# A change to a kernel

A Trainium2 kernel in Tile for eight cores. Each change is traced through the code before it is run; then its result is given, and at the end why.

## The inputs

From the reference program:

~~~python
D_MODEL = 1024
BATCH = 1
SEQ = 128
DEPTH = 2
DEC_BATCH = 1
DEC_SEQ = 512
PAST_LEN = 128
GRID_W = 64
FNET_GROUPS = 4
FNET_GDIM = 64
FNET_WIDTH = FNET_GROUPS * FNET_GDIM
RET_HEADS = 6
RET_DK = 64
RET_DV = 64
HG_HEADS = 6
HG_DK = 64
HG_DV = 64
RET_WIDTH = RET_HEADS * RET_DV
HG_WIDTH = HG_HEADS * HG_DV
MIX_WIDTH = FNET_WIDTH + RET_WIDTH + HG_WIDTH
IN_SIZES = (FNET_WIDTH,
            RET_HEADS * RET_DK, RET_HEADS * RET_DK, RET_WIDTH, RET_WIDTH,
            HG_HEADS * HG_DK, HG_HEADS * HG_DK, HG_HEADS * HG_DK, HG_WIDTH, HG_WIDTH)
IN_WIDTH = sum(IN_SIZES)
D_FF = -(-(8 * D_MODEL) // (3 * 256)) * 256
CHUNK = 64
ROPE_BASE = 10000.0
LN_EPS = 1e-5
N_MOD = 6
ALPHA = (2 * DEPTH) ** 0.25
BETA = (8 * DEPTH) ** -0.25
kernel_name = "hybrid_fnet_retnet_hgrn2_diffusion_step"
_drawn_inputs = setup_float32
def setup_float32(seed: int = 0) -> dict:
    key = jax.random.key(0)
    ks = jax.random.split(key, 17)
    f32 = jnp.float32
    def nrm(k, shape, s):
        return s * jax.random.normal(k, shape, f32)
    base_decay = np.log(-np.log(1.0 - 2.0 ** (-5.0 - np.arange(RET_HEADS))))
    return {
        "x_prompt": nrm(ks[0], (BATCH, SEQ, D_MODEL), 1.0),
        "x_sample": nrm(ks[1], (DEC_BATCH, DEC_SEQ, D_MODEL), 1.0),
        "c": nrm(ks[2], (DEC_BATCH, D_MODEL), 1.0),
        "state_ret": nrm(ks[3], (DEC_BATCH, DEPTH, 2, RET_HEADS, RET_DK, RET_DV), 0.5),
        "state_hgrn": nrm(ks[4], (DEC_BATCH, DEPTH, 2, HG_HEADS, HG_DK, HG_DV), 0.5),
        "c_ctx": nrm(ks[5], (D_MODEL,), 1.0),
        "w_mod": nrm(ks[6], (DEPTH, D_MODEL, N_MOD * D_MODEL), 0.5 * D_MODEL ** -0.5),
        "b_mod": nrm(ks[7], (DEPTH, N_MOD * D_MODEL), 0.02),
        "w_in": nrm(ks[8], (DEPTH, D_MODEL, IN_WIDTH), D_MODEL ** -0.5),
        "w_out": nrm(ks[9], (DEPTH, MIX_WIDTH, D_MODEL), BETA * MIX_WIDTH ** -0.5),
        "ret_log_decay": jnp.asarray(base_decay, f32) + nrm(ks[10], (DEPTH, 2, RET_HEADS), 0.05),
        "hg_lower_bound": nrm(ks[11], (2, DEPTH, HG_HEADS * HG_DK), 1.0),
        "ln_g": 1.0 + nrm(ks[12], (DEPTH, 2, D_MODEL), 0.02),
        "ln_b": nrm(ks[13], (DEPTH, 2, D_MODEL), 0.02),
        "w_gate": nrm(ks[14], (DEPTH, D_MODEL, D_FF), D_MODEL ** -0.5),
        "w_up": nrm(ks[15], (DEPTH, D_MODEL, D_FF), D_MODEL ** -0.5),
        "w_down": nrm(ks[16], (DEPTH, D_FF, D_MODEL), BETA * D_FF ** -0.5),
    }
def setup_float32(seed=0):
    import zlib
    import numpy as np
    out = dict(_drawn_inputs(seed))
    spreads = {}
    factors = {'state_ret': 7.103, 'state_hgrn': 169.257}
    for name, (base, spread) in spreads.items():
        noise = np.random.default_rng([zlib.crc32(name.encode()), seed]).standard_normal(out[name].shape)
        drawn = base * np.exp(spread * noise) if base else spread * noise
        out[name] = __import__('jax').numpy.asarray(drawn.astype(out[name].dtype))
    for name, factor in factors.items():
        out[name] = (out[name] * factor).astype(out[name].dtype)
    return out
def setup_inputs():
    return {k: jnp.asarray(v).astype(jnp.bfloat16) for k, v in setup_float32(0).items()}
~~~

## The kernel

This version passes the check below. Parts that the changes do not touch are left out, as marked.

~~~python
import numpy as np
import ml_dtypes
import concourse.bass as bass
from concourse import mybir
BF = mybir.dt.bfloat16
F32 = mybir.dt.float32
U8 = mybir.dt.uint8
AF = mybir.ActivationFunctionType
ALU = mybir.AluOpType
NBF = ml_dtypes.bfloat16
EIGHT = ("core_a", "core_b", "hbm")
ALPHA = float(4.0 ** 0.25)
EPS = 1e-5
CLAMP = -40.0
NL = 7
def input_shard_spec():
    return {
        "w_gate": (None, None, EIGHT),
        "w_up": (None, None, EIGHT),
    }
def _constants():
    c = {}
# ... lines 23 to 59 left out
    ang = np.concatenate([np.tile(inv[:, None] * (pos // 64)[None], (2, 1)), np.tile(inv[:, None] * (pos % 64)[None], (2, 1))], 0)
# ... lines 61 to 78 left out
def kernel(tc, ins, outs):
    nc = tc.nc
    G = [list(range(8))]
    V, S, P, PE = nc.vector, nc.scalar, nc.gpsimd, nc.tensor
# ... lines 83 to 87 left out
    with ExitStack() as es:
# ... lines 89 to 94 left out
        def raw(pool, tag, cols, name):
            return pool.tile([128, cols], BF, name=name, tag=tag)[:, :]
        def k3(a, k):
            return a.rearrange("p (k t) -> p k t", k=k)
        def dbl(name):
            return pp.tile([128, 1024], F32, name=name, tag="pp")
        def sgl(name, dt=F32):
            return sg.tile([128, 512 if dt == F32 else 1024], dt, name=name, tag="sg")
        def mm(out, lhsT, rhs, first, last):
            PE.matmul(out, lhsT, rhs, start=first, stop=last)
        sva = cp.tile([16, 128], BF, name="sva")
        svl = cp.tile([64, 128], BF, name="svl")
        svb = cp.tile([96, 128], BF, name="svb")
        xs = k3(raw(ap, "A", 5760, "xs")[:, 0:5120], 5)
        nc.sync.dma_start(out=sva[0:8, :], in_=ins["c_ctx"][:].rearrange("(k p) -> k p", p=128))
        nc.sync.dma_start(out=sva[8:16, :], in_=ins["c"][0, :].rearrange("(k p) -> k p", p=128))
# ... lines 111 to 113 left out
        def const(name, shape, dt, arr, eng=None):
            tl = cp.tile(shape, dt, name=name)
            npdt = NBF if dt == BF else np.uint8
            src = nc.inline_tensor(np.ascontiguousarray(arr.reshape(128, -1)).astype(npdt), name="ct_" + name)
            dst = tl[:] if len(shape) == 2 else tl[:].rearrange("p a b -> p (a b)") if len(shape) == 3 else tl[:].rearrange("p a b c -> p (a b c)")
            (eng or nc.sync).dma_start(out=dst, in_=src[:, :])
            return tl
        mats = const("mats", [128, 5, 128], BF, con["mats"])
        IDN, CMAT, B1, ONE, ROT = (mats[:, i, :] for i in range(5))
        wmod = [k3(raw(wp, tg, n, f"wm_{tg}")[:, 0:6144], 8) for tg, n in (("gu", 6144), ("wd", 24576))]
        def load_wm(l, lo, hi):
            nt = (hi - lo) // 8
            for h in range(0, nt, 2):
                o = 16 * lo + 128 * h
                nc.sync.dma_start(out=wmod[l][:, :, o:o + 256], in_=ins["w_mod"][l, :, bass.ds(pid * (128 * nt) + 128 * (lo + h), 256)].rearrange("(k p) n -> p k n", p=128))
        load_wm(0, 0, 16)
        lgb = cp.tile([128, 4], BF, name="lgb")
        hl = cp.tile([128, 2], BF, name="hl")
        nc.sync.dma_start(out=svb[:], in_=ins["b_mod"][:, :].rearrange("l (k p) -> (l k) p", p=128))
        def load_win(l, gate=None):
            wt = k3(raw(wp, "wt", 4096, f"wt{l}"), 8)
            wv = wp.tile([128, 8, 192], BF, name=f"wv{l}", tag="wv")
            wu = wp.tile([128, 8, 128], BF, name=f"wu{l}", tag="wu")
# ... lines 137 to 140 left out
            W = ins["w_in"]
            off = {"rq": 256, "rk": 640, "rv": 1024, "rg": 1408, "hq": 1792, "hff": 2176, "hfb": 2560, "hi": 2944, "hg": 3328}
            def ld(dst, base):
                nc.sync.dma_start(out=dst, in_=W[l, :, bass.ds(hd * 64 + base, 64)].rearrange("(k p) n -> p k n", p=128))
# ... lines 145 to 157 left out
        win = [load_win(0)]
        nc.sync.dma_start(out=lgb[:], in_=ins["ret_log_decay"][:, :, bass.ds(hd, 1)].rearrange("l a o -> o (l a)").to_broadcast([128, 4]))
        xo = raw(ap, "hallp", 1024, "xo")[0:80, :]
        nc.sync.dma_start(out=xo[0:16, :], in_=ins["x_prompt"][0, bass.ds(pid * 16, 16), :])
# ... lines 162 to 172 left out
        wdft = cp.tile([128, 64], BF, name="wdft")
# ... lines 174 to 176 left out
        for l in range(2):
            tl = cp.tile([128, 2, 64], BF, name=f"s0_{l}")
# ... lines 179 to 186 left out
        def load_wo(l):
            wo = k3(raw(wp, "wo", 8192, "wo"), 8)
            W = ins["w_out"]
            nc.sync.dma_start(out=wo[0:64, 0:6, :], in_=W[l, 256:640, :].rearrange("(r p) n -> p r n", p=64))
            nc.sync.dma_start(out=wo[64:128, 0:6, :], in_=W[l, 640:1024, :].rearrange("(r p) n -> p r n", p=64))
            nc.sync.dma_start(out=wo[:, 6:8, :], in_=W[l, 0:256, :].rearrange("(h p) n -> p h n", p=128))
            return wo
        def load_gu(l):
            gu = raw(wp, "gu", 6144, "gu")
            wg, wu = k3(gu[:, 0:2816], 8), k3(gu[:, 2816:5632], 8)
            nc.sync.dma_start(out=wg, in_=ins["w_gate"][l].rearrange("(k p) n -> p k n", p=128))
            nc.sync.dma_start(out=wu, in_=ins["w_up"][l].rearrange("(k p) n -> p k n", p=128))
            return wg, wu
        def load_wd(l):
            wd = raw(wp, "wd", 24576, "wd").rearrange("p (f r n) -> p f r n", f=3, r=8)
            src = ins["w_down"][l].rearrange("(r f) n -> f r n", f=352)
            for ft in range(3):
                n = 128 if ft < 2 else 96
                for rr in range(0, 8, 2):
                    nc.sync.dma_start(out=wd[0:n, ft, rr:rr + 2, :], in_=src[ft * 128:ft * 128 + n, rr:rr + 2, :])
            return wd
        epst = cp.tile([128, 1], F32, name="epst")
        V.memset(epst[:], EPS)
        ms = tc.manual_schedule(engines={mybir.EngineType.PE, mybir.EngineType.Activation, mybir.EngineType.DVE})
        ms.__enter__()
        pre = wp.tile([128, 8192], BF, name="pre", tag="wo")[:, :].bitcast(F32)
        it = pre[:, 0:896]
        P.iota(it, [[1, 896]], base=-384, channel_multiplier=-1, allow_small_or_imprecise_dtypes=True)
        dpos, dneg = pre[:, 896:1792], pre[:, 1792:2688]
        deq = cp.tile([128, 896], BF, name="deq")[:, :]
        V.tensor_scalar(dpos, it, 0.0, None, op0=ALU.max)
        V.tensor_scalar(dneg, it, -1.0, 0.0, op0=ALU.mult, op1=ALU.max)
        V.tensor_scalar(deq, it, 0.0, None, op0=ALU.is_equal)
        i512 = pre[0:64, 3584:4096]
        P.iota(i512, [[1, 512]], base=1, channel_multiplier=0, allow_small_or_imprecise_dtypes=True)
        pst = sgl("svT", BF)
        PE.transpose(pst[:, 0:16], sva[:, :], IDN[0:16, 0:16])
        csv = cp.tile([128, 16], F32, name="csv")
        V.tensor_copy(csv[:], pst[:, 0:16])
        svT = cp.tile([128, 64], F32, name="svT")
        bT = cp.tile([128, 2, 48], F32, name="bT")
        def silu_parts(dst, gc, e, shape_l):
            S.activation(e, gc, AF.Exp, scale=-1.0)
            S.activation(e, e, AF.Ln, bias=1.0)
            S.activation(dst, e, AF.Exp, scale=-1.0)
        cc16 = cp.tile([128, 16], F32, name="cc16")
        ce = cp.tile([128, 16], F32, name="ce")
        csg = cp.tile([128, 16], F32, name="csg")
        cT = cp.tile([128, 2, 8], BF, name="cT")
        V.tensor_scalar(cc16[:], csv[:], CLAMP, None, op0=ALU.max)
        silu_parts(csg[:], cc16[:], ce[:], None)
        V.tensor_tensor(cT[:].rearrange("p a k -> p (a k)"), csv[:], csg[:], op=ALU.mult)
        mods = []
        def bias_table():
            pst = sgl("svbT", BF)
            PE.transpose(pst[:, 0:96], svb[:, :], IDN[0:96, 0:96])
            V.tensor_copy(bT[:].rearrange("p l c -> p (l c)"), pst[:, 0:96])
            for o in (8, 32):
                V.tensor_scalar(bT[:, :, o:o + 8], bT[:, :, o:o + 8], 1.0, None, op0=ALU.add)
        def ln_params():
            pst = sgl("svlT", BF)
            PE.transpose(pst[:, 0:64], svl[:, :], IDN[0:64, 0:64])
            V.tensor_copy(svT[:], pst[:, 0:64])
        def mod_send(l, lo, hi):
# ... lines 251 to 255 left out
            mine = cp.tile([128, 2 * nt], F32, name=f"modm{l}_{nt}")
            S.copy(mine[:], ps[:, 0:2 * nt])
            allm = cp.tile([128, 8, 2 * nt], F32, name=f"moda{l}_{nt}")
# ... lines 259 to 262 left out
        def mod_finish(l, lo, hi, allm):
            V.tensor_tensor(mods[l][:, lo:hi, :], allm[:].rearrange("p r (i c) -> p (r i) c", c=2), bT[:, l, lo:hi].rearrange("p (r o) -> p r o", o=1).to_broadcast([128, hi - lo, 2]), op=ALU.add)
        def modulation(l, lo, hi):
            mod_finish(l, lo, hi, mod_send(l, lo, hi))
        def expand(name, src2, tag):
            tl = cp.tile([128, 8, 80], BF, name=name, tag=tag)
            for c, (a, b) in enumerate(((0, 16), (16, 80))):
                S.copy(tl[:, :, a:b], src2(c).to_broadcast([128, 8, b - a]))
            return tl
        def mod_table(l, chunk):
            return expand(f"mt{chunk}_{l}", lambda c: mods[l][:, 8 * chunk:8 * chunk + 8, c:c + 1], f"mt{chunk}")
        def ln_table(base, l, a):
            o = base + 16 * l + 8 * a
            return expand(f"lt{base}{a}_{l}", lambda c: svT[:, o:o + 8].rearrange("p (k o) -> p k o", o=1), f"lt{base}{a}")
        def tables_a(l):
            return dict(g1=mod_table(l, 2), ga=ln_table(0, l, 0), ba=ln_table(32, l, 0), sh2=mod_table(l, 3), sc2=mod_table(l, 4))
        def tables_b(l):
            return dict(g2=mod_table(l, 5), gc=ln_table(0, l, 1), bc=ln_table(32, l, 1))
        mods = [cp.tile([128, 48, 2], F32, name=f"mods{l}") for l in range(2)]
        st = ap.tile([128, 5, 2, 6], F32, name="bnst")
        mv = ap.tile([128, 5, 2], F32, name="bnmv")
        rs5 = ap.tile([128, 2, 5], F32, name="rs5")
        def norm(b):
            V.scalar_tensor_tensor(rs5[:, 1, b:b + 1], mv[:, b, 0:1], -1.0, rs5[:, 0, b:b + 1], op0=ALU.mult, op1=ALU.mult)
            if b in (2, 4):
                V.tensor_scalar(xs[:, b, :], xs[:, b, :], rs5[:, 0, b:b + 1], rs5[:, 1, b:b + 1], op0=ALU.mult, op1=ALU.add)
            else:
                S.activation(xs[:, b, :], xs[:, b, :], AF.Identity, scale=rs5[:, 0, b:b + 1], bias=rs5[:, 1, b:b + 1])
        allm0 = None
        for b in range(5):
            for q in range(2):
                V.bn_stats(st[:, b, q, :], xs[:, b, 512 * q:512 * q + 512])
            V.bn_aggr(mv[:, b, :], st[:, b, :, :].rearrange("p a b -> p (a b)"))
            S.activation(rs5[:, 0, b:b + 1], mv[:, b, 1:2], AF.Ln, bias=epst[:])
            S.activation(rs5[:, 0, b:b + 1], rs5[:, 0, b:b + 1], AF.Exp, scale=-0.5)
            if b > 0:
                norm(b - 1)
# ... lines 300 to 304 left out
        zm = cp.tile([128, 1], F32, name="zm")
        hT0 = k3(raw(ap, "D", 5120, "hT0"), 8)
        for k in range(8):
            ps = sgl("xT", BF)
            for b in range(5):
                PE.transpose(ps[:, 128 * b:128 * b + 128], xs[:, b, 128 * k:128 * k + 128], IDN)
            for c, (a, b) in ((1, (0, 512)), (0, (512, 640))):
                if k in (1, 4, 6):
                    S.activation(hT0[:, k, a:b], ps[:, a:b], AF.Identity, scale=mods[0][:, 8 + k, c:c + 1], bias=mods[0][:, k, c:c + 1])
                else:
                    V.tensor_scalar(hT0[:, k, a:b], ps[:, a:b], mods[0][:, 8 + k, c:c + 1], mods[0][:, k, c:c + 1], op0=ALU.mult, op1=ALU.add)
        V.tensor_scalar(zm[:], mods[0][:, 0:1, 0], 0.0, None, op0=ALU.mult)
        ms.__exit__(None, None, None)
        ip = ap.tile([128, 1], F32, name="ip")
        P.iota(ip[:], [[0, 1]], base=0, channel_multiplier=1, allow_small_or_imprecise_dtypes=True)
        lg = cp.tile([128, 4], F32, name="lg")
        lg5 = cp.tile([128, 4], F32, name="lg5")
        lgn = cp.tile([128, 4], F32, name="lgn")
        lg127 = cp.tile([128, 4], F32, name="lg127")
        T = [cp.tile([128, 896], BF, name=f"T{l}") for l in range(2)]
        XF = [cp.tile([64, 512], BF, name=f"XF{l}") for l in range(2)]
        XB = [cp.tile([64, 512], BF, name=f"XB{l}") for l in range(2)]
        ZT = [cp.tile([128, 2], F32, name=f"Z{l}") for l in range(2)]
        hm = cp.tile([128, 1], F32, name="hm")
        he = cp.tile([128, 2], F32, name="he")
        lb = cp.tile([128, 1], F32, name="lb")
        oml = cp.tile([128, 1], F32, name="oml")
        def decay_tables(l):
            f, b = 2 * l, 2 * l + 1
            if l == 0:
                S.activation(lg[:], lgb[:], AF.Exp, bias=zm[:])
                V.tensor_scalar(lg[:], lg[:], -1.0, None, op0=ALU.mult)
                V.tensor_scalar(lg5[:], lg[:], 513.0, None, op0=ALU.mult)
                V.tensor_scalar(lgn[:], lg[:], -1.0, None, op0=ALU.mult)
                V.tensor_scalar(lg127[:], lg[:], 127.0, None, op0=ALU.mult)
            else:
                V.scalar_tensor_tensor(hm[:], hl[:, 0:1], zm[:], hl[:, 1:2], op0=ALU.add, op1=ALU.max)
                V.tensor_scalar(he[:], hl[:], hm[:], None, op0=ALU.subtract)
                S.activation(he[:], he[:], AF.Exp)
                V.tensor_tensor(hm[:], he[:, 0:1], he[:, 1:2], op=ALU.add)
                V.reciprocal(hm[:], hm[:])
                V.tensor_tensor(lb[:], he[:, 1:2], hm[:], op=ALU.mult)
                V.tensor_tensor(oml[:], he[:, 0:1], hm[:], op=ALU.mult)
            xx = pre[:, 2688:3584]
            V.tensor_scalar(xx, dpos, lg[:, f:f + 1], None, op0=ALU.mult)
            V.scalar_tensor_tensor(xx, dneg, lg[:, b:b + 1], xx, op0=ALU.mult, op1=ALU.add)
            S.activation(T[l][:], xx, AF.Exp)
            P.tensor_tensor(T[l][:], T[l][:], deq, op=ALU.add)
            S.activation(XF[l][:], i512, AF.Exp, scale=lg[0:64, f:f + 1])
            S.activation(XB[l][:], i512, AF.Exp, scale=lgn[0:64, b:b + 1], bias=lg5[0:64, b:b + 1])
            S.activation(ZT[l][:, 0:1], ip[:], AF.Exp, scale=lgn[:, f:f + 1], bias=lg127[:, f:f + 1])
            S.activation(ZT[l][:, 1:2], ip[:], AF.Exp, scale=lg[:, b:b + 1])
        qz = []
        for l in range(NL + 2):
            z = cp.tile([128, 512], BF, name=f"qz{l}")
            P.memset(z[:], 0.0)
            qz.append(z)
        zer = cp.tile([128, 320], BF, name="zer")
        P.memset(zer[:], 0.0)
        ysb = cp.tile([128, 5, 2, 48], BF, name="ysb")
        P.memset(ysb[:], 0.0)
        stsrc = cp.tile([128, 2, 2, 64], BF, name="stsrc")
        def wv_dft(l):
            wt, wv, wu = win[l]
            wuT = k3(raw(ap, "hallp", 1024, "wuT"), 8)
            ps = sgl("wuTp", BF)
            for k in range(8):
                PE.transpose(ps[:, 128 * k:128 * k + 128], wu[:, k, :], IDN)
            S.copy(wuT[:].rearrange("p k t -> p (k t)"), ps[:, :])
            ps = sgl("wyp")
            for k in range(8):
                mm(ps[:, 64 * k:64 * k + 64], wuT[:, k, :], wdft[:, :], True, True)
            S.copy(wv[:, :, 128:192], ps[:, :].rearrange("p (k t) -> p k t", k=8))
        def owner_x():
            ps = sgl("xoT", BF)
            for k in range(8):
                PE.transpose(ps[:, 80 * k:80 * k + 80], xo[:, 128 * k:128 * k + 128], IDN[0:80, 0:80])
            xT = ap.tile([128, 8, 80], BF, name="xT", tag="xr0")
            V.tensor_copy(xT[:], ps[:, 0:640].rearrange("p (k t) -> p k t", k=8))
            return xT
        def keep_warm(src, n, w=512):
            ps = sgl("warm")
            for _ in range(n):
                mm(ps[:, 0:w], IDN, src, True, True)
        xcnt = [0]
        def lnorm(y, fill=0):
            ps, ps2 = sgl("mu"), sgl("ex2")
            sq = k3(raw(rp, "E", 640, "sq"), 8)
            V.tensor_tensor(sq, y, y, op=ALU.mult)
            for k in range(8):
                mm(ps[:, 0:80], ONE, y[:, k, :], k == 0, k == 7)
            yc = k3(raw(rp, "K", 640, "yc"), 8)
            m2 = rp.tile([128, 80], F32, name="m2", tag="m2")
            rstd = rp.tile([128, 80], BF, name="rstd", tag="rstd")
            S.activation(m2[:], ps[:, 0:80], AF.Square)
            V.tensor_tensor(yc, y, ps[:, 0:80].rearrange("p (o t) -> p o t", o=1).to_broadcast([128, 8, 80]), op=ALU.subtract)
            for k in range(8):
                mm(ps2[:, 0:80], ONE, sq[:, k, :], k == 0, k == 7)
            keep_warm(sq.rearrange("p k t -> p (k t)")[:, 0:512], fill)
            V.tensor_tensor(m2[:], ps2[:, 0:80], m2[:], op=ALU.subtract)
            V.tensor_scalar(m2[:], m2[:], 0.0, None, op0=ALU.max)
            S.activation(m2[:], m2[:], AF.Ln, bias=epst[:])
            S.activation(rstd[:], m2[:], AF.Exp, scale=-0.5)
            yn = k3(raw(rp, "K", 640, "yn"), 8)
            V.tensor_tensor(yn, yc, rstd[:].rearrange("p (o t) -> p o t", o=1).to_broadcast([128, 8, 80]), op=ALU.mult)
            return yn
        def prescale(x):
            xa = k3(raw(ap, "sgg", 640, "xa"), 8)
            S.mul(xa, x[:], ALPHA)
            return xa
        def residual(ps, gtab, xa, gt, bt):
            psv = ps[:, :].rearrange("p (h z) -> p h z", h=2)[:, :, 0:320]
            y = raw(rp, "E", 640, "y")
            t = raw(rp, "K", 640, "yt")
            V.tensor_tensor(t.rearrange("p (h z) -> p h z", h=2), psv, gtab[:].rearrange("p (h m) t -> p h (m t)", h=2), op=ALU.mult)
            V.tensor_tensor(k3(y, 8), k3(t, 8), xa, op=ALU.add)
            yn = lnorm(k3(y, 8), 12)
            xcnt[0] += 1
            xn = ap.tile([128, 8, 80], BF, name="xn", tag=f"xr{xcnt[0] % 2}")
            V.tensor_tensor(yn, yn, gt[:], op=ALU.mult)
            V.tensor_tensor(xn[:], yn, bt[:], op=ALU.add)
            return xn
        def modulate_ag(x, sct, sht, name):
            yn = lnorm(x[:], 22)
            h = k3(raw(rp, "E", 640, "hmod"), 8)
            V.tensor_tensor(yn, yn, sct[:], op=ALU.mult)
            V.tensor_tensor(h[:], yn, sht[:], op=ALU.add)
            hb_ = raw(ap, "D", 5120, name + "s")
            hasl = [k3(hb_[:, 2048 * i:2048 * i + 2048], 4) for i in range(2)]
            hap = k3(raw(ap, "hallp", 1024, name + "p"), 8)
            with tc.collective(replica_groups=G, shared_outs=[hasl[0], hasl[1], hap[:]], sems=3) as cc:
                n0 = cc.remote_dma_broadcast_einops(hasl[0], h[:, 0:4, 16:80], remote_sem=cc.sems[0], repeat="R p k t -> S p k (R t)")
                n1 = cc.remote_dma_broadcast_einops(hasl[1], h[:, 4:8, 16:80], remote_sem=cc.sems[1], repeat="R p k t -> S p k (R t)")
                n2 = cc.remote_dma_broadcast_einops(hap[:], h[:, :, 0:16], remote_sem=cc.sems[2], repeat="R p k t -> S p k (R t)")
                cc.wait_inc(cc.sems[0], n0, acquire=[hasl[0]])
                cc.wait_inc(cc.sems[1], n1, acquire=[hasl[1]])
                cc.wait_inc(cc.sems[2], n2, acquire=[hap[:]])
            has = lambda k: hasl[k // 4][:, k % 4, :]
            return has, (lambda k: hap[:, k, :]), (lambda k, b: has(k)[:, 128 * b:128 * b + 128] if b < 4 else hap[:, k, :])
        hsel = (lambda k: hT0[:, k, 0:512]), (lambda k: hT0[:, k, 512:640]), (lambda k, b: hT0[:, k, 128 * b:128 * b + 128])
        def owner_view(tl):
            return tl[:, :, 16:80], tl[:, :, 0:16]
        ta, tb, xT = None, None, None
        for l in range(2):
            wt, wv, wu = win[l]
            hs, hp, hb = hsel
            def load_ffn():
                gu = raw(wp, "gu", 6144, "gu")
                wd = raw(wp, "wd", 24576, "wd").rearrange("p (f r n) -> p f r n", f=3, r=8)
                wg, wup = k3(gu[:, 0:2816], 8), k3(gu[:, 2816:5632], 8)
                if l == 1:
                    S.copy(gu[0:1, 0:5632].rearrange("p (a b) -> p a b", a=2)[:, :, 0:1], hp(0)[0:1, 0:2].rearrange("p (a b) -> p a b", b=1))
                    S.copy(wd[0:1, :, :, :].rearrange("p f r n -> p (f r) n")[:, :, 0:1], hp(0)[0:1, 0:24].rearrange("p (a b) -> p a b", b=1))
# ... lines 458 to 460 left out
                for ft in range(3):
                    n = 128 if ft < 2 else 96
                    for rr in range(8):
                        nc.sync.dma_start(out=wd[0:n, ft, rr:rr + 1, :], in_=src[ft * 128:ft * 128 + n, rr:rr + 1, :])
# ... lines 465 to 468 left out
            def f32t(name, tag=None):
                return raw(ap, tag or name, 1280, name).bitcast(F32)
            def bft(name, tag=None):
                return raw(ap, tag or name, 640, name)
            def proj(tile_i):
                ps = dbl(f"pj{tile_i}")
                for k in range(8):
                    mm(ps[:, 0:512], wt[:, k, 128 * tile_i:128 * tile_i + 128], hs(k), k == 0, k == 7)
                for k in range(8):
                    mm(ps[:, 512:640], wt[:, k, 128 * tile_i:128 * tile_i + 128], hp(k), k == 0, k == 7)
                return ps
            ps = proj(2)
            fc, u, L1 = f32t("fc"), f32t("u"), f32t("L1")
            V.tensor_scalar(fc, ps[:, 0:640], CLAMP, None, op0=ALU.max)
            S.activation(u, fc, AF.Exp, scale=-1.0)
            S.activation(L1, u, AF.Ln, bias=1.0)
            kk = bft("kk")
            if l == 0:
                nlf = bft("nlf", "ta")
                V.tensor_copy(nlf, L1)
            else:
                nlf = bft("nlf", "ta")
                S.activation(u, u, AF.Ln, bias=1.0, scale=lb[:])
                V.tensor_tensor(nlf, L1, u, op=ALU.subtract)
            S.activation(wt[:, :, 192:256], wt[:, :, 128:192], AF.Identity, bias=zm[:])
            ps1 = proj(1)
            V.tensor_tensor(fc, fc, L1, op=ALU.add)
            S.activation(kk, fc, AF.Exp, scale=-1.0)
            if l == 1:
                V.tensor_scalar(kk, kk, oml[:], None, op0=ALU.mult)
            pst = sgl("nlT", BF)
            for b in range(5):
                PE.transpose(pst[:, 128 * b:128 * b + 128], nlf[:, 128 * b:128 * b + 128], IDN)
            nlT = k3(bft("nlT"), 5)
            S.copy(nlT.rearrange("p b c -> p (b c)"), pst[:, 0:640])
            gq, sgm, qq = bft("gq", "tb"), bft("sgm", "tc"), bft("qq")
            e1 = raw(rp, "F", 1280, "e1").bitcast(F32)
            V.tensor_scalar(gq, ps1[:, 0:640], CLAMP, None, op0=ALU.max)
            silu_parts(sgm, gq, e1, None)
            V.tensor_tensor(qq, gq, sgm, op=ALU.mult)
# ... lines 509 to 512 left out
            EXS, INP, INS, EXP, ALLM = (tri[:, i, :] for i in range(5))
            vsb = k3(bft("vsb"), 5)
            box = {}
            def values():
                for b0, nb in ((0, 2), (2, 2), (4, 1)):
                    ps = sgl("vp")
                    for b in range(nb):
                        for k in range(8):
                            mm(ps[:, 192 * b:192 * b + 192], hb(k, b0 + b), wv[:, k, :], k == 0, k == 7)
                    pv = ps[:, 0:192 * nb].rearrange("p (b n) -> p b n", b=nb)
                    S.copy(vsb[:, b0:b0 + nb, :], pv[:, :, 0:128])
                    for cs in range(2):
                        S.copy(ysb[:, b0:b0 + nb, cs, :].rearrange("p b (h x) -> p b h x", h=3)[:, :, 0:3:2, :], pv[:, :, 128 + 32 * cs:160 + 32 * cs].rearrange("p b (h x) -> p b h x", h=2))
            def rope_qk():
                ps = proj(0)
                qk, t1, t2 = bft("qk", "ta"), bft("t1", "tb"), bft("t2", "tc")
                S.copy(qk, ps[:, 0:640])
                ps = dbl("rot")
                mm(ps[:, 0:512], ROT, qk[:, 0:512], True, True)
                mm(ps[:, 512:640], ROT, qk[:, 512:640], True, True)
                P.tensor_tensor(t1, qk, rope[:, 0, :], op=ALU.mult)
                V.tensor_tensor(t2, ps[:, 0:640], rope[:, 1, :], op=ALU.mult)
                box["qr"] = qr = bft("qr")[0:64, :]
                box["kr"] = kr = bft("kr")[0:64, :]
                V.tensor_tensor(qr, t1[0:64, :], t2[0:64, :], op=ALU.add)
                V.tensor_tensor(kr, t1[64:128, :], t2[64:128, :], op=ALU.add)
                box["qs0"] = qs0 = bft("qs0")[:, 0:512]
                P.tensor_tensor(qs0[0:64, :], qr[:, 0:512], XF[l][:], op=ALU.mult)
                P.tensor_tensor(qs0[64:128, :], qr[:, 0:512], XB[l][:], op=ALU.mult)
            def gates():
                ps = proj(3)
                box["gg"] = gg = bft("gg")
                sgg = bft("sgg", "sgg")
                V.tensor_scalar(gg, ps[:, 0:640], CLAMP, None, op0=ALU.max)
                silu_parts(sgg, gg, raw(rp, "F", 1280, "e2").bitcast(F32), None)
                P.tensor_tensor(gg, gg, sgg, op=ALU.mult)
            def ret_scores(jbs):
                qr, kr = box["qr"], box["kr"]
                for jb in jbs:
                    ps = sgl("rs")
                    if jb < 4:
                        mm(ps[:, :], kr[:, 128 * jb:128 * jb + 128], qr[:, 0:512], True, True)
                        V.tensor_tensor(arf[:, 512 * jb:512 * jb + 512], ps[:, :], T[l][:, 384 - 128 * jb:896 - 128 * jb], op=ALU.mult)
                    else:
                        mm(ps[:, 0:128], kr[:, 512:640], qr[:, 512:640], True, True)
                        V.tensor_tensor(arf[:, 2048:2176], ps[:, 0:128], T[l][:, 384:512], op=ALU.mult)
            def ret_out():
                box["o"] = o = dbl("o")
                mm(o[0:64, 0:512], s0[l][:, 0, :], box["qs0"], True, False)
                for jb in range(4):
                    mm(o[0:64, 0:512], vsb[:, jb, 0:64], arf[:, 512 * jb:512 * jb + 512], False, jb == 3)
                mm(o[0:64, 512:640], vsb[:, 4, 0:64], arf[:, 2048:2176], True, True)
            def fnet():
                psF = dbl("F")
                for jb in range(4):
                    for cs in range(2):
                        mm(psF[0:48, 0:512], ysb[:, jb, cs, :], d512[:, jb, cs, :], jb == 0 and cs == 0, jb == 3 and cs == 1)
                for cs in range(2):
                    mm(psF[0:48, 512:640], ysb[:, 4, cs, :], d128[:, cs, :], cs == 0, cs == 1)
                box["fsrc"] = fsrc = raw(ap, "L1", 1280, "fsrc")[0:16, :].rearrange("p (h s t) -> p h s t", h=2, s=8)
                for h in range(2):
                    S.copy(fsrc[:, h, :, 16:80], psF[32 * h:32 * h + 16, 0:512].rearrange("p (s t) -> p s t", s=8))
                    S.copy(fsrc[:, h, :, 0:16], psF[32 * h:32 * h + 16, 512:640].rearrange("p (s t) -> p s t", s=8))
            def level_q(Q, E, s):
                w3 = lambda a: a.rearrange("p (b h s) -> p b h s", h=2, s=s)
                V.tensor_tensor(w3(Q[0:64, :])[:, :, 1, :], w3(qq[0:64, 0:512])[:, :, 1, :], w3(E[0:64, :])[:, :, 1, :], op=ALU.mult)
                V.tensor_tensor(w3(Q[64:128, :])[:, :, 0, :], w3(qq[64:128, 0:512])[:, :, 0, :], w3(E[64:128, :])[:, :, 0, :], op=ALU.mult)
            def lev_a(lev):
                psD = sgl("D")
                for b in range(4):
                    mm(psD[0:64, 128 * b:128 * b + 128], nlT[:, b, 0:64], mfc[:, lev, :], True, True)
                    mm(psD[64:128, 128 * b:128 * b + 128], nlT[:, b, 64:128], mbc[:, lev, :], True, True)
                E = rp.tile([128, 512], BF, name="E", tag="E")
                K = rp.tile([128, 512], BF, name="K", tag="K")
                S.activation(E[:], psD[:, :], AF.Exp)
                (V if lev == 6 else P).tensor_tensor(K[:], kk[:, 0:512], E[:], op=ALU.mult)
                level_q(qz[lev], E, 1 << lev)
                box[lev] = K
            def lev_b(lev):
                K = box[lev]
                psS = sgl("S")
                for b in range(4):
                    mm(psS[:, 128 * b:128 * b + 128], K[:, 128 * b:128 * b + 128], qz[lev][:, 128 * b:128 * b + 128], True, True)
                sv4 = psS[:, :].rearrange("p (b t) -> p b t", b=4)
                if lev == NL - 1:
                    S.copy(ahd, sv4)
                else:
                    V.copy_predicated(ahd, mask[:, lev:lev + 1, :].to_broadcast([128, 4, 128]), sv4)
            def diag():
                psS = sgl("S")
                for b in range(4):
                    mm(psS[:, 128 * b:128 * b + 128], kk[:, 128 * b:128 * b + 128], qq[:, 128 * b:128 * b + 128], True, True)
                V.copy_predicated(ahd, mask[:, NL - 1:NL, :].to_broadcast([128, 4, 128]), psS[:, :].rearrange("p (b t) -> p b t", b=4))
            def lev_a7():
                psD = sgl("D")
                for b in range(4):
                    mm(psD[0:64, 128 * b:128 * b + 128], nlT[:, b, 0:64], EXS if b in (0, 2) else INP, True, True)
                    mm(psD[64:128, 128 * b:128 * b + 128], nlT[:, b, 64:128], EXP if b in (1, 3) else INS, True, True)
                E = rp.tile([128, 512], BF, name="E", tag="E")
                K = rp.tile([128, 512], BF, name="K", tag="K")
                S.activation(E[:], psD[:, :], AF.Exp)
                P.tensor_tensor(K[:], kk[:, 0:512], E[:], op=ALU.mult)
                level_q(qz[7], E, 128)
                box[7] = K
            def lev_b7():
                K = box[7]
                psS = sgl("S")
                for jb in range(4):
                    mm(psS[:, 128 * jb:128 * jb + 128], K[:, 128 * jb:128 * jb + 128], qz[7][:, 128 * (jb ^ 1):128 * (jb ^ 1) + 128], True, True)
                for h in range(2):
                    S.copy(ah[:, 1024 * h + 256 * h + 128:1024 * h + 256 * h + 128 + 768].rearrange("p (j x) -> p j x", x=384)[:, :, 0:128], psS[:, 256 * h:256 * h + 256].rearrange("p (j x) -> p j x", j=2))
            def lev_a8():
                psD = sgl("D")
                for b in range(4):
                    co = slice(128 * b, 128 * b + 128)
                    fw = [(b, EXS if b < 2 else INP)] + ([(1, ALLM)] if b == 0 else [(2, ALLM)] if b == 3 else [])
                    bw = [(b, INS if b < 2 else EXP)] + ([(1, ALLM)] if b == 0 else [(2, ALLM)] if b == 3 else [])
                    for i, (bb, m) in enumerate(fw):
                        mm(psD[0:64, co], nlT[:, bb, 0:64], m, i == 0, i == len(fw) - 1)
                    for i, (bb, m) in enumerate(bw):
                        mm(psD[64:128, co], nlT[:, bb, 64:128], m, i == 0, i == len(bw) - 1)
                E = rp.tile([128, 512], BF, name="E", tag="E")
                K = rp.tile([128, 512], BF, name="K", tag="K")
                S.activation(E[:], psD[:, :], AF.Exp)
                P.tensor_tensor(K[:], kk[:, 0:512], E[:], op=ALU.mult)
                level_q(qz[8], E, 256)
                box[8] = K
            def lev_b8():
                K = box[8]
                for j2 in range(2):
                    i0 = 256 if j2 == 0 else 0
                    psS = sgl("S")
                    for j in range(2):
                        jb = 2 * j2 + j
                        mm(psS[:, 256 * j:256 * j + 256], K[:, 128 * jb:128 * jb + 128], qz[8][:, i0:i0 + 256], True, True)
                    S.copy(ah[:, 1024 * j2:1024 * j2 + 1024].rearrange("p (j i) -> p j i", j=2)[:, :, i0:i0 + 256], psS[:, :].rearrange("p (j i) -> p j i", j=2))
            def initial():
                psD = sgl("D")
                for b in range(4):
                    co = slice(128 * b, 128 * b + 128)
                    fw = [(b, INP)] + [(x, ALLM) for x in range(b)]
                    bw = [(b, INS)] + [(x, ALLM) for x in range(b + 1, 4)]
                    for i, (bb, m) in enumerate(fw):
                        mm(psD[0:64, co], nlT[:, bb, 0:64], m, i == 0, i == len(fw) - 1)
                    for i, (bb, m) in enumerate(bw):
                        mm(psD[64:128, co], nlT[:, bb, 64:128], m, i == 0, i == len(bw) - 1)
                E = rp.tile([128, 512], BF, name="E", tag="E")
                S.activation(E[:], psD[:, :], AF.Exp)
                box["Q0"] = Q = rp.tile([128, 512], BF, name="Q", tag="K")
                V.tensor_tensor(Q[:], qq[:, 0:512], E[:], op=ALU.mult)
            def prompt_decay():
                psD = dbl("Dp")
                for lev in range(8):
                    co = slice(128 * lev, 128 * lev + 128)
                    mm(psD[0:64, co], nlT[:, 4, 0:64], mfc[:, lev, :] if lev < 7 else EXS, True, True)
                    mm(psD[64:128, co], nlT[:, 4, 64:128], mbc[:, lev, :] if lev < 7 else EXP, True, True)
                E = raw(ap, "u", 1280, "Ep")[:, 0:1024]
                S.activation(E, psD[:, :], AF.Exp)
                box["Kp"] = K = raw(ap, "hallp", 1024, "Kp")
                box["Qp"] = Q = aa[:, 4864:5760]
                V.tensor_tensor(k3(Q, 7), hmask[:], qq[:, 512:640].rearrange("p (o t) -> p o t", o=1).to_broadcast([128, 7, 128]), op=ALU.mult)
                P.tensor_tensor(k3(K, 8), k3(E, 8), kk[:, 512:640].rearrange("p (o t) -> p o t", o=1).to_broadcast([128, 8, 128]), op=ALU.mult)
                V.tensor_tensor(Q, Q, E[:, 0:896], op=ALU.mult)
            def prompt_scores():
                K, Q = box["Kp"], box["Qp"]
                psS = dbl("Sp")
                for lev in range(7):
                    mm(psS[:, 128 * lev:128 * lev + 128], K[:, 128 * lev:128 * lev + 128], Q[:, 128 * lev:128 * lev + 128], True, True)
                mm(psS[:, 896:1024], kk[:, 512:640], qq[:, 512:640], True, True)
                S.copy(ahp, psS[:, 768:896])
                for lev in list(range(6)) + [7]:
                    V.copy_predicated(ahp, mask[:, min(lev, 6), :], psS[:, 128 * lev:128 * lev + 128])
            def prompt_states():
                K, kr = box["Kp"], box["kr"]
                pst = sgl("kfT", BF)
                PE.transpose(pst[:, 0:128], K[:, 896:1024], IDN)
                PE.transpose(pst[:, 128:192], kr[:, 512:640], IDN[0:64, 0:64])
                kf = ap.tile([128, 2, 128], BF, name="kf")
                S.copy(kf[:, 1, :], pst[:, 0:128])
                for d in range(2):
                    V.tensor_scalar(kf[:, 0, 64 * d:64 * d + 64], pst[:, 128:192], ZT[l][:, d:d + 1], None, op0=ALU.mult)
                ps = sgl("fst")
                mm(ps[:, 0:64], kf[:, 0, :], vsb[:, 4, 0:64], True, True)
                mm(ps[:, 64:128], kf[:, 1, :], vsb[:, 4, 64:128], True, True)
                S.copy(stsrc[:, l, :, :].rearrange("p a v -> p (a v)"), ps[:, 0:128])
            lev_a(6)
            if l == 0:
                xT = owner_x()
                wv_dft(0)
            values()
            if l == 0:
                decay_tables(0)
                ln_params()
            lev_a(0)
            lev_b(6)
            rope_qk()
            lev_a(1)
            lev_b(0)
            gates()
            if l == 0:
                modulation(0, 16, 48)
                modulation(1, 0, 48)
                decay_tables(1)
            lev_a(2)
            lev_b(1)
            prompt_decay()
            lev_a(3)
            lev_b(2)
            lev_a(4)
            lev_b(3)
            ret_scores((0, 1))
            prompt_scores()
            lev_a(5)
            lev_b(4)
            ret_scores((2, 3, 4))
            lev_a7()
            lev_b(5)
            diag()
            lev_a8()
            lev_b7()
            ret_out()
            initial()
            lev_b8()
            fnet()
            o, gg = box["o"], box["gg"]
            mm(o[64:128, 512:640], vsb[:, 4, 64:128], ahp, True, True)
            mm(o[64:128, 0:512], s0[l][:, 1, :], box["Q0"][:], True, False)
            for jb in range(4):
                mm(o[64:128, 0:512], vsb[:, jb, 64:128], ah[:, 512 * jb:512 * jb + 512], False, jb == 3)
            ob = bft("ob", "tb")
            S.copy(ob, o[:, 0:640])
            oc = dbl("oc")
            mm(oc[:, 0:512], CMAT, ob[:, 0:512], True, True)
            mm(oc[:, 512:640], CMAT, ob[:, 512:640], True, True)
            osq = bft("osq", "tc")
            S.activation(osq, oc[:, 0:640], AF.Square)
            var = dbl("ov")
            mm(var[:, 0:512], B1, osq[:, 0:512], True, True)
            mm(var[:, 512:640], B1, osq[:, 512:640], True, True)
            rst = f32t("rst", "u")
            og = f32t("og", "fc")
            V.tensor_tensor(og, oc[:, 0:640], gg, op=ALU.mult)
            S.activation(rst, var[:, 0:640], AF.Ln, bias=epst[:])
            S.activation(rst, rst, AF.Exp, scale=-0.5)
            msrc = k3(bft("msrc"), 8)
            ms, mp = owner_view(msrc)
            k8 = lambda a: a.rearrange("p (s t) -> p s t", s=8)
            V.tensor_tensor(ms, k8(rst[:, 0:512]), k8(og[:, 0:512]), op=ALU.mult)
            V.tensor_tensor(mp, k8(rst[:, 512:640]), k8(og[:, 512:640]), op=ALU.mult)
            fsrc = box["fsrc"]
            mall = k3(bft("mall", "qr"), 8)
            fall = ap.tile([128, 2, 80], BF, name="fall")
            with tc.collective(replica_groups=G, shared_outs=[mall[:], fall[:]], sems=2) as cc:
# ... lines 766 to 768 left out
                cc.wait_inc(cc.sems[0], n, acquire=[mall[:]])
            keep_warm(osq[:, 0:512], 16)
            prompt_states()
            if l == 0:
# ... lines 773 to 775 left out
            for m in range(8):
                oo = 512 * (m // 4) + 80 * (m % 4)
                for k in [6, 7, 0, 1, 2, 3, 4, 5]:
                    rhs = mall[:, k, :] if k < 6 else fall[:, k - 6, :]
                    mm(ps[:, oo:oo + 80], wo[:, k, 128 * m:128 * m + 128], rhs, k == 6, k == 5)
            keep_warm(mall[:].rearrange("p k t -> p (k t)")[:, 0:480], 6, 480)
            x1 = residual(ps, ta["g1"], prescale(xT), ta["ga"], ta["ba"])
            hs2, hp2, _ = modulate_ag(x1, ta["sc2"], ta["sh2"], "hall")
            if l == 0:
                ta = tables_a(1)
                sh1, sc1 = mod_table(1, 0), mod_table(1, 1)
                win.append(load_win(1, hp2(0)[0:1, :]))
            else:
                stall = k3(raw(wp, "wt", 4096, "stall")[:, 0:2048], 8)
                with tc.collective(replica_groups=G, shared_outs=[stall[:]], sems=1) as cc:
                    n = cc.remote_dma_broadcast_einops(stall[:], stsrc[:].rearrange("p l a v -> p (l a v)"), remote_sem=cc.sems[0], repeat="R p f -> S p R f")
                    cc.wait_inc(cc.sems[0], n, acquire=[stall[:]])
                for ll in range(2):
                    for a in range(2):
                        for d in range(2):
                            nc.sync.dma_start(out=outs[2 + a][0, ll, d, :, :, :].rearrange("h d v -> d h v"), in_=stall[64 * d:64 * d + 64, 0:6, 128 * ll + 64 * a:128 * ll + 64 * a + 64])
            hall3 = [k3(bft(f"hd{i}", tg), 8) for i, tg in enumerate(("nlT", "vsb", "msrc"))]
            hsrc = [k3(bft(f"hs{i}", tg), 8) for i, tg in enumerate(("kk", "qq", "gg"))]
            V.memset(hsrc[2], 0.0)
            for ft in range(3):
                n_ = 128 if ft < 2 else 96
                pg, pu = dbl("pg"), dbl("pu")
                for w, pt in ((wg, pg), (wup, pu)):
# ... lines 804 to 809 left out
                gs = raw(rp, "K", 640, "gs")
                V.tensor_scalar(gc[0:n_, :], pg[0:n_, 0:640], CLAMP, None, op0=ALU.max)
                silu_parts(gs[0:n_, :], gc[0:n_, :], ge[0:n_, :], None)
                V.tensor_tensor(gc[0:n_, :], gc[0:n_, :], pu[0:n_, 0:640], op=ALU.mult)
# ... lines 814 to 824 left out
            for ft in range(3):
                n_ = 128 if ft < 2 else 96
                for m in range(8):
                    oo = 512 * (m // 4) + 80 * (m % 4)
                    for r in range(8):
                        mm(ps[:, oo:oo + 80], wd[0:n_, ft, r, 128 * m:128 * m + 128], hall3[ft][0:n_, r, :], False, ft == 2 and r == 7 and m % 4 == 3)
            keep_warm(hall3[2].rearrange("p k t -> p (k t)")[:, 0:512], 6)
            xT = residual(ps, tb["g2"], prescale(x1), tb["gc"], tb["bc"])
            if l == 0:
# ... lines 834 to 839 left out
        S.copy(xf[:], pst[0:80, :])
        xall = k3(raw(wp, "wo", 8192, "xall")[0:80, :], 8)
        with tc.collective(replica_groups=G, shared_outs=[xall[:]], sems=1) as cc:
            n = cc.remote_dma_broadcast_einops(xall[:], xf[:], remote_sem=cc.sems[0], repeat="R p f -> S p R f")
# ... lines 844 to 847 left out
~~~

## The check

Each version is built for the chip and then run in the instruction-level simulator with its race detector on. The run must end, and the outputs must be finite and agree with the reference within bounds. A version can fail by a data race, a semaphore race, a deadlock, NaN or inf, wrong values, a read of memory that it has not written, or a refusal by the build. The simulator fills memory that was never written with NaN and refuses most reads of bytes that still belong to an earlier tile. Tile gives a tile its slot at its first write; tiles of one tag take their slots in the order in which the code first writes them, while other ready work may be reordered; a deadlock over slots is found when the kernel is built.

## Change 1, to the kernel above

~~~diff
--- before.py
+++ after.py
@@ -401,10 +401,8 @@
             for k in range(8):
                 mm(ps2[:, 0:80], ONE, sq[:, k, :], k == 0, k == 7)
             keep_warm(sq.rearrange("p k t -> p (k t)")[:, 0:512], fill)
-            V.tensor_tensor(m2[:], ps2[:, 0:80], m2[:], op=ALU.subtract)
-            V.tensor_scalar(m2[:], m2[:], 0.0, None, op0=ALU.max)
-            S.activation(m2[:], m2[:], AF.Ln, bias=epst[:])
-            S.activation(rstd[:], m2[:], AF.Exp, scale=-0.5)
+            V.scalar_tensor_tensor(m2[:], ps2[:, 0:80], EPS, m2[:], op0=ALU.add, op1=ALU.subtract)
+            P.tensor_scalar(rstd[:], m2[:], EPS, -0.5, op0=ALU.max, op1=ALU.pow)
             yn = k3(raw(rp, "K", 640, "yn"), 8)
             V.tensor_tensor(yn, yc, rstd[:].rearrange("p (o t) -> p o t", o=1).to_broadcast([128, 8, 80]), op=ALU.mult)
             return yn
~~~

### Trace

1. The diff has one hunk, inside `lnorm`.
 - Removed: the DVE subtract into `m2`, the DVE clamp at 0.0, the ACT `Ln` with `bias=epst[:]`, and the ACT `Exp` with `scale=-0.5` into `rstd`.
 - Added: `V.scalar_tensor_tensor(m2[:], ps2[:, 0:80], EPS, m2[:], op0=ALU.add, op1=ALU.subtract)`, which reads PSUM `ps2` and SBUF `m2`, both [128, 80], and writes `m2`.
 - Added: `P.tensor_scalar(rstd[:], m2[:], EPS, -0.5, op0=ALU.max, op1=ALU.pow)`, which reads fp32 `m2` and writes bf16 `rstd`, tag "rstd". No tile, tag or shape is new.

2. Arithmetic: is the operand order right? The printed use `V.scalar_tensor_tensor(rs5[:, 1, b:b + 1], mv[:, b, 0:1], -1.0, rs5[:, 0, b:b + 1], ...)` has the order in0, scalar, in1, so the new line gives (ps2 + EPS) - m2. With E[y²]=2.0 and mean²=0.25 that is 1.75001. The old chain took max(1.75, 0) and added `epst`, memset to `EPS`, inside `Ln`: also 1.75001. Exp of -0.5 times its log is the -0.5 power, 0.7559 both ways.

3. Does the clamp still guard the power? For a cancelled variance of -3e-6 the old path gives 0 + 1e-5. The new path gives 7e-6, raised by the max to 1e-5. For -1e-3, both give 1e-5. The identity max(v + EPS, EPS) = max(v, 0) + EPS holds for every v up to rounding, and the base of the power is never below 1e-5. No NaN arises here; the largest result is about 316, in range for bf16.

4. Does adding EPS before the subtraction lose it? `ps2` is fp32 in PSUM and `m2` is fp32. Near 2.0 an fp32 step is about 2.4e-7, so 1e-5 survives. At a far larger E[y²] it could round away, but then the cancellation already limits the old subtraction alike. `rstd` was bf16 before and stays bf16, so its rounding before the `yn` multiply is the same size.

5. Operand legality on DVE: one input is in PSUM and one in SBUF. The Trainium skill's PSUM page allows a Vector instruction at most one PSUM tensor input, which this meets. There is one SBUF tensor input, so the two-quadrant hang does not apply. Output and in1 are the same `m2` range with identical walk, so each element is read before its own write.

6. Operand legality on Pool: the Trainium skill says GpSimd cannot access PSUM. `m2` and `rstd` come from `rp.tile([128, 80], ...)`, next to the SBUF tiles "E" and "K" of `rp`, which Pool already reads and writes (`P.tensor_tensor(K[:], kk[:, 0:512], E[:], ...)`). Both scalars are immediates. Is `pow` available to Pool's `tensor_scalar`? The Trainium skill does not say; nothing printed shows `ALU.pow` either. This remains an open build risk, without evidence of a refusal.

7. Who writes the bytes before each read? `S.activation(m2[:], ps[:, 0:80], AF.Square)` writes `m2`. The k loop writes `ps2` columns 0:80, from start at k=0 through stop at k=7. DVE then rewrites `m2`, Pool reads it and writes all 80 columns of `rstd`, and DVE reads `rstd` for `yn`. The edges ACT to DVE, DVE to Pool and Pool to DVE are tracked tile accesses, so Tile emits the waits. The removed DVE-to-ACT and ACT-to-DVE edges have no other customer.

8. Slots: `ps2` is still last read by the first DVE statement after `keep_warm`, so its "sg" release is not later. `yc` and then `yn` on "K" keep their first-write order. `rstd` is first written at the same place, and its prior holder's last reader, a `yn` multiply, precedes it. With `fill` 12, 22 or 0 the warm matmuls write only their own "sg" tile.

9. Can the Pool queue form a cycle with the collectives? In `residual` the Pool op depends on matmuls fed by the already awaited `mall` and `fall`; in `modulate_ag` it precedes the send of `h`. Even with waits on Pool, the op depends only on earlier data, and every core runs the same order. The neighbouring `modulate_ag` send follows it by data through `yn` and `h`, so no backward edge appears. In the final layer-1 `residual` the earlier `stall` exchange does not consume this `rstd`.

10. Forecast: a pass is expected. The riskiest new access is Pool's read of `m2` and write of `rstd`; the SBUF `rp` allocation and tracked DVE-Pool-DVE edges close its memory and ordering questions. The residual doubt is acceptance of `pow` on Pool.

Verdict before the run: it passes the check (chance of passing: 87 in 100).

### Result

The version was refused by the build.

~~~text
AssertionError: tensor_scalar on nc.gpsimd: op0=max and op1=pow must each be one of bypass, add, subtract, mult, max, min, is_equal, is_gt, is_ge, is_le, is_lt, the Pool engine's TENSOR_SCALAR op set (neuron-cc: NCC_IXCG966 "Instruction engine check failed (Pool)"; a bit-vector op pair is a Vector-engine-only form there, NCC_IBIR766). not_equal and the bit-vector ops run on nc.vector.tensor_scalar; divide, pow, mod and abs_max on neither engine's tensor_scalar
~~~

## Why change 1 failed

Another version passed the same check. Against the failing version (the hunks that bear on the fault; 5 others are left out):

~~~diff
--- before.py
+++ after.py
@@ -401,8 +401,10 @@
             for k in range(8):
                 mm(ps2[:, 0:80], ONE, sq[:, k, :], k == 0, k == 7)
             keep_warm(sq.rearrange("p k t -> p (k t)")[:, 0:512], fill)
-            V.scalar_tensor_tensor(m2[:], ps2[:, 0:80], EPS, m2[:], op0=ALU.add, op1=ALU.subtract)
-            P.tensor_scalar(rstd[:], m2[:], EPS, -0.5, op0=ALU.max, op1=ALU.pow)
+            V.tensor_tensor(m2[:], ps2[:, 0:80], m2[:], op=ALU.subtract)
+            V.tensor_scalar(m2[:], m2[:], 0.0, None, op0=ALU.max)
+            S.activation(m2[:], m2[:], AF.Ln, bias=epst[:])
+            S.activation(rstd[:], m2[:], AF.Exp, scale=-0.5)
             yn = k3(raw(rp, "K", 640, "yn"), 8)
             V.tensor_tensor(yn, yc, rstd[:].rearrange("p (o t) -> p o t", o=1).to_broadcast([128, 8, 80]), op=ALU.mult)
             return yn
~~~

The build stops on the added line `P.tensor_scalar(rstd[:], m2[:], EPS, -0.5, op0=ALU.max, op1=ALU.pow)`. By the message, each op of a Pool `tensor_scalar` must be one of bypass, add, subtract, mult, max, min, is_equal, is_gt, is_ge, is_le or is_lt. `op0=max` is in that set and `op1=pow` is not, so the assertion fails when the instruction is built, before any schedule, slot or value matters.

The rule that decides the case comes from the message. The message adds that `pow` is accepted on neither engine's `tensor_scalar`, so issuing the same line on the Vector engine would also fall outside the rule (not run).

Hunk 1 of the repair removes the line. It restores the DVE subtract, the clamp at 0.0, and `AF.Ln` with `bias=epst[:]` followed by `AF.Exp` with `scale=-0.5`. That chain forms the -0.5 power on ScalarE with no `pow` at all, so the repair cures the fault and does not merely silence the assertion. The preceding `scalar_tensor_tensor` line is not named by the message; its removal goes with the restored chain.

On a chip. The build refuses this version, so no program exists and nothing reaches a chip.

The trace in hindsight. Step 6 met the deciding operation and left it open: "Is `pow` available to Pool's `tensor_scalar`? The Trainium skill does not say". Step 10 then listed it only as "The residual doubt", and the verdict gave a chance of 87 in 100, so an unverified operation was counted as likely to build. The printed code showed a warning sign: no line uses `ALU.pow`, and every inverse square root shown goes through `AF.Ln` and `AF.Exp` on ScalarE. That is a hint and not a proof; the op set itself stands in the message.

Step 10 also ranked the risks wrongly: it put Pool's read of `m2` and write of `rstd` first, and `pow`, which decided the case, last.

Step 3 says the old and the new path agree up to rounding; its own example of -3e-6 yields 1e-5 on each, which is right. Step 9 finds no Pool queue cycle, which is right for the printed collectives, since the op depends only on earlier data and the `modulate_ag` send follows it by data; the build stopped before the run could test it.

To carry over. When a change moves arithmetic to another engine's `tensor_scalar`, check each of `op0` and `op1` against that engine's permitted op set; `pow` is in neither the Pool nor the Vector set.
